# A change to a kernel

A Trainium2 kernel in Tile for eight cores. Each change is traced through the code before it is run; then its result is given, and at the end why.

## The inputs

From the reference program:

~~~python
D_MODEL = 1024
BATCH = 1
SEQ = 1024
DEPTH = 1
GRID_W = 64
N_ATT_HEADS = 8
ATT_HEAD_DIM = 64
D_ATT = N_ATT_HEADS * ATT_HEAD_DIM
WIN_H_MAX = 8
WIN_W = 16
Q_BLOCK_W = 16
KV_BLOCK_W = Q_BLOCK_W + WIN_W
N_COL_BLOCKS = GRID_W // Q_BLOCK_W
D_REC = D_MODEL
N_REC_BLOCKS = 16
REC_BLOCK = D_REC // N_REC_BLOCKS
CONV_W = 4
LRU_C = 8.0
N_DIR = 2
D_FF = 4 * D_MODEL
EPS = 1e-6
D_IN = 3 * D_ATT + 2 * D_REC + 2 * D_MODEL
SPLITS = [int(v) for v in np.cumsum([D_ATT, D_ATT, D_ATT, D_REC, D_REC, D_MODEL])]
kernel_name = "hybrid_natten_rglru_gated_encoder"
_drawn_inputs = setup_float32
def setup_float32(seed: int = 0) -> dict:
    key = jax.random.key(0)
    ks = jax.random.split(key, 20)
    f32 = jnp.float32
    nrm = lambda k, shape, fan_in: jax.random.normal(k, shape, f32) * (fan_in ** -0.5)
    x = jax.random.normal(ks[0], (BATCH, SEQ, D_MODEL), f32)
    ln1_g = 1.0 + 0.05 * jax.random.normal(ks[1], (DEPTH, D_MODEL), f32)
    w_in = nrm(ks[2], (DEPTH, D_MODEL, D_IN), D_MODEL)
    b_in = 0.02 * jax.random.normal(ks[3], (DEPTH, D_IN), f32)
    rpb = 0.02 * jax.random.normal(ks[4], (DEPTH, N_ATT_HEADS, 2 * WIN_H_MAX - 1, 2 * WIN_W - 1), f32)
    w_att_o = nrm(ks[5], (DEPTH, D_ATT, D_MODEL), D_ATT)
    conv_w = nrm(ks[6], (DEPTH, CONV_W, D_REC), CONV_W)
    conv_b = 0.02 * jax.random.normal(ks[7], (DEPTH, D_REC), f32)
    w_rg_a = nrm(ks[8], (DEPTH, N_DIR, N_REC_BLOCKS, REC_BLOCK, REC_BLOCK), REC_BLOCK)
    b_rg_a = 0.02 * jax.random.normal(ks[9], (DEPTH, N_DIR, D_REC), f32)
    w_rg_i = nrm(ks[10], (DEPTH, N_DIR, N_REC_BLOCKS, REC_BLOCK, REC_BLOCK), REC_BLOCK)
    b_rg_i = 0.02 * jax.random.normal(ks[11], (DEPTH, N_DIR, D_REC), f32)
    a_c = jax.random.uniform(ks[12], (DEPTH, N_DIR, D_REC), f32, 0.9, 0.999)
    a0 = a_c ** (1.0 / LRU_C)
    lru_lambda = jnp.log(a0) - jnp.log1p(-a0)
    w_rec_o = nrm(ks[13], (DEPTH, D_REC, D_MODEL), D_REC)
    w_out = nrm(ks[14], (DEPTH, D_MODEL, D_MODEL), D_MODEL)
    ln2_g = 1.0 + 0.05 * jax.random.normal(ks[15], (DEPTH, D_MODEL), f32)
    w_ff1 = nrm(ks[16], (DEPTH, D_MODEL, D_FF), D_MODEL)
    w_ff2 = nrm(ks[17], (DEPTH, D_FF, D_MODEL), D_FF)
    lnf_g = 1.0 + 0.05 * jax.random.normal(ks[18], (D_MODEL,), f32)
    return {"x": x, "ln1_g": ln1_g, "w_in": w_in, "b_in": b_in, "rpb": rpb,
            "w_att_o": w_att_o, "conv_w": conv_w, "conv_b": conv_b,
            "w_rg_a": w_rg_a, "b_rg_a": b_rg_a, "w_rg_i": w_rg_i, "b_rg_i": b_rg_i,
            "lru_lambda": lru_lambda, "w_rec_o": w_rec_o, "w_out": w_out,
            "ln2_g": ln2_g, "w_ff1": w_ff1, "w_ff2": w_ff2, "lnf_g": lnf_g}
def setup_float32(seed=0):
    import zlib
    import numpy as np
    out = dict(_drawn_inputs(seed))
    spreads = {}
    factors = {'rpb': 37.053, 'b_rg_a': 34.065, 'b_rg_i': 25.203}
    for name, (base, spread) in spreads.items():
        noise = np.random.default_rng([zlib.crc32(name.encode()), seed]).standard_normal(out[name].shape)
        drawn = base * np.exp(spread * noise) if base else spread * noise
        out[name] = __import__('jax').numpy.asarray(drawn.astype(out[name].dtype))
    for name, factor in factors.items():
        out[name] = (out[name] * factor).astype(out[name].dtype)
    return out
def setup_inputs():
    return {k: jnp.asarray(v).astype(jnp.bfloat16) for k, v in setup_float32(0).items()}
~~~

## The kernel

This version passes the check below.

~~~python
import concourse.bass as bass
from concourse import mybir
from concourse.masks import make_identity
from concourse.replica_groups import get_cc_xor_peer_info
BF = mybir.dt.bfloat16
F32 = mybir.dt.float32
AF = mybir.ActivationFunctionType
OP = mybir.AluOpType
AX = mybir.AxisListType
C8 = ("core_a", "core_b", "hbm")
EPS = 1e-6
KP = ((0, 1), (1, 3), (3, 5), (5, 8))
NC = 4
NEG = -1e30
def input_shard_spec():
    return {
        "x": (None, C8, None),
        "rpb": (None, C8, None, None),
        "conv_w": (None, None, C8),
        "conv_b": (None, C8),
        "w_rg_a": (None, None, C8, None, None),
        "b_rg_a": (None, None, C8),
        "w_rg_i": (None, None, C8, None, None),
        "b_rg_i": (None, None, C8),
        "lru_lambda": (None, None, C8),
        "w_ff1": (None, None, "hbm"),
        "w_ff2": (None, "hbm", None),
    }
def kernel(tc, ins, outs):
    nc = tc.nc
    G = [list(range(8))]
    V, S, T, P = nc.vector, nc.scalar, nc.tensor, nc.gpsimd
    import contextlib
    es = contextlib.ExitStack()
    with es:
        es.enter_context(tc.manual_schedule())
        wp = es.enter_context(tc.sbuf_pool(name="wp", bufs=1))
        wm = es.enter_context(tc.sbuf_pool(name="wm", bufs=1))
        keep = es.enter_context(tc.sbuf_pool(name="keep", bufs=1))
        psum = es.enter_context(tc.psum_pool(name="psum", bufs=4))
        dram = es.enter_context(tc.tile_pool(name="dram", bufs=1, space=bass.MemoryType.DRAM))
        ph1 = tc.sbuf_pool(name="ph1", bufs=1)
        p1 = ph1.__enter__()
        def bank(name):
            return psum.tile([128, 512], F32, tag="bank", name=name)
        def scbank(name):
            return psum.tile([128, 512], F32, tag="sc", bufs=4, name=name)
        def after(inst, other):
            tc.add_manual_dep(inst.ins, other.ins.name,
                              mybir.DependencyInfo(mybir.DependencyClass.Sync, mybir.DependencyReason.DATA),
                              reason="weight load pacing")
        attR = keep.tile([128, 8, 64], BF, name="attR")
        recR = keep.tile([128, 8, 128], BF, name="recR")
        gaR = keep.tile([128, 8, 128], BF, name="gaR")
        grR = keep.tile([128, 8, 128], BF, name="grR")
        xs = keep.tile([128, 1024], BF, name="xs")
        ident = keep.tile([128, 128], BF, name="ident")
        xsL = keep.tile([128, NC, 256], BF, name="xsL")
        cols = keep.tile([128, 48], F32, name="cols")
        halfc = keep.tile([128, 48], F32, name="halfc")
        ssq = keep.tile([128, 16], F32, name="ssq")
        epst = keep.tile([128, 1], F32, name="epst")
        quart = keep.tile([128, 1], F32, name="quart")
        bq8 = keep.tile([128, 1], F32, name="bq8")
        sp = keep.tile([128, 4, 2], F32, name="sp")
        n4 = keep.tile([128, 2], F32, name="n4")
        sm = keep.tile([128, 8, 4], F32, name="sm")
        fin = keep.tile([128, 16], F32, name="fin")
        pair = keep.tile([128, 64], F32, name="pair")
        quad = keep.tile([128, 128], F32, name="quad")
        rows1 = p1.tile([8, 128], BF, name="rows1")
        rows = p1.tile([48, 128], BF, name="rows")
        diagr = p1.tile([128, 128], BF, name="diagr")
        junk = p1.tile([128, 1024], BF, name="junk")
        zero = p1.tile([128, 512], BF, name="zero")
        hown = p1.tile([128, 8, 128], BF, name="hown")
        diag = p1.tile([128, 4, 128], BF, name="diag")
        wg = p1.tile([128, 4, 128], BF, name="wg")
        wqk = p1.tile([128, 8, 2, 64], BF, name="wqk")
        wv = p1.tile([128, 8, 64], BF, name="wv")
        vTs = p1.tile([128, 4, 8, 32], BF, name="vTs")
        wp2 = p1.tile([128, 1024], F32, name="wp2")
        upad = p1.tile([128, 1028], BF, name="upad")
        bias_ = [p1.tile([128, 1552], BF, name=f"bias{h}") for h in range(2)]
        bias = [b[:, 0:1536].rearrange("p (n k) -> p n k", n=4) for b in bias_]
        qT = p1.tile([128, 1024], BF, name="qT")
        kT = p1.tile([128, 1024], BF, name="kT")
        vsb = p1.tile([128, 4, 4, 64], BF, name="vsb")
        prs = [p1.tile([128, 384], BF, name=f"pr{i}") for i in range(4)] + [bias_[0][:, i * 384:(i + 1) * 384] for i in range(4)]
        pTs = [p1.tile([128, 2, 3, 128], BF, name=f"pT{i}") for i in range(4)]
        st = [p1.tile([128, 384], F32, name=f"st{i}") for i in range(4)]
        attT = p1.tile([128, 512], BF, name="attT")
        ta = [p1.tile([128, 1024], F32, name=f"ta{d}") for d in range(2)]
        ti = [p1.tile([128, 1024], BF, name=f"ti{d}") for d in range(2)]
        a2 = [p1.tile([128, 1024], F32, name=f"a2{d}") for d in range(2)]
        wu = p1.tile([128, 1024], BF, name="wu")
        mu = [p1.tile([128, 1024], BF, name=f"mu{d}") for d in range(2)]
        uc = p1.tile([128, 1024], BF, name="uc")
        gy = p1.tile([128, 1024], BF, name="gy")
        rec = p1.tile([128, 1024], BF, name="rec")
        wi = [p1.tile([128, 8, 128], BF, name=f"wi{s}") for s in range(4)]
        hT = [p1.tile([128, 8, 128 * (b - a)], BF, name=f"hT{a}") for a, b in KP]
        gt = [junk, p1.tile([128, 1024], BF, name="gt1")]
        watt = wm.tile([128, 4, 1024], BF, name="watt", offset=0)
        wrec = wm.tile([128, 8, 1024], BF, name="wrec", offset=8192)
        wout = wm.tile([128, 8, 1024], BF, name="wout", offset=24576)
        w1 = [wp.tile([128, 8, 512], BF, name=f"w1_{m}") for m in range(4)]
        tb = dram.tile([4, 16, 15, 32], BF, name="tb")
        neg = rec[0:64, 0:480]
        V.memset(neg, NEG)
        V.memset(epst[:], EPS)
        V.memset(rows[:], 0.0)
        V.memset(zero[:], 0.0)
        V.memset(quart[:], 0.25)
        V.memset(upad[:, 0:2], 0.0)
        V.memset(upad[:, 1026:1028], 0.0)
        nc.scalar.dma_start(out=xs[:], in_=ins["x"][0])
        nc.scalar.dma_start(out=rows1[:], in_=ins["ln1_g"][0].rearrange("(a c) -> a c", c=128))
        pid = nc.sync.partition_id()
        make_identity(nc, ident[:])
        S.activation(fin[:, 0:1], epst[:], AF.Sqrt)
        w_in = ins["w_in"][0].rearrange("(k p) c -> p k c", p=128)
        w_big = w_in[:, :, 1536:5632].rearrange("p k (s c) -> p k s c", s=4)
        w_qkv = w_in[:, :, 0:1536].rearrange("p k (s c) -> p k s c", s=3)
        b_in = ins["b_in"]
        bqkv = b_in[:, 0:1536].rearrange("o (s c) -> o s c", s=3)
        nc.sync.dma_start(out=wi[0][:], in_=w_big[:, :, 0, bass.ds(pid * 128, 128)])
        for s in range(2):
            nc.sync.dma_start(out=wqk[:, :, s, :], in_=w_qkv[:, :, s, bass.ds(pid * 64, 64)])
        nc.gpsimd.dma_start(out=tb[:].rearrange("n c d k -> (n c) (d k)"), in_=neg)
        nc.sync.dma_start(out=rows[1:5, :], in_=b_in[0, 1536:5632].rearrange("(s c) -> s c", s=4)[:, bass.ds(pid * 128, 128)])
        nc.sync.dma_start(out=rows[0:1, :].rearrange("o (s c) -> o s c", s=2), in_=bqkv[:, 0:2, bass.ds(pid * 64, 64)])
        nc.sync.dma_start(out=rows[32:33, :].rearrange("o (s c) -> o s c", s=2),
                          in_=bqkv[:, 2, bass.ds(pid * 64, 64)].unsqueeze(1).broadcast_to([1, 2, 64]))
        ccm = tc.collective(
            replica_groups=G, sems=8,
            shared_outs=[t[:] for t in hT] + [attR[:], recR[:], gaR[:], grR[:]])
        cc = ccm.__enter__()
        nc.gpsimd.dma_start(out=rows[9:10, :], in_=ins["conv_b"][:])
        nc.gpsimd.dma_start(out=rows[10:12, :], in_=ins["b_rg_a"][0])
        nc.gpsimd.dma_start(out=rows[12:14, :], in_=ins["b_rg_i"][0])
        tap = tb[:]
        rp = ins["rpb"][0, 0]
        def tbap(off, dims):
            return bass.AP(tensor=tap.tensor, offset=tap.offset + off, ap=dims)
        def rpap(off, dims):
            return bass.AP(tensor=rp.tensor, offset=rp.offset + off, ap=dims)
        CS, NS = 480, 7680
        for n in (1, 2):
            nc.sync.dma_start(out=tbap(n * NS, [[CS + 1, 16], [32, 15], [1, 16]]),
                              in_=rpap(7, [[0, 16], [31, 15], [1, 16]]))
        nc.sync.dma_start(out=tbap(0, [[32, 15], [CS, 8], [1, 16]]),
                          in_=rpap(15, [[31, 15], [-1, 8], [1, 16]]))
        nc.sync.dma_start(out=tbap(8 * CS, [[CS + 1, 8], [32, 15], [1, 16]]),
                          in_=rpap(7, [[0, 8], [31, 15], [1, 16]]))
        nc.sync.dma_start(out=tbap(3 * NS + 8, [[CS + 1, 8], [32, 15], [1, 16]]),
                          in_=rpap(7, [[0, 8], [31, 15], [1, 16]]))
        nc.sync.dma_start(out=tbap(8 * CS + 3 * NS + 16, [[32, 15], [CS, 8], [1, 16]]),
                          in_=rpap(7, [[31, 15], [-1, 8], [1, 16]]))
        wb = scbank("warm")
        for _ in range(6):
            T.matmul(wb[:], zero[:, 0:128], zero[:], start=True, stop=True)
        pst1 = psum.tile([128, 8], BF, tag="sc", bufs=4, name="pst1")
        T.transpose(pst1[:], rows1[:], ident[0:8, 0:8])
        T.matmul(wb[:], zero[:, 0:128], zero[:], start=True, stop=True)
        S.activation(junk[:, 0:512], xs[:, 0:512], AF.Square, accum_out=ssq[:, 0:1])
        V.scalar_tensor_tensor(hown[:, 4:8, :].rearrange("p a b -> p (a b)"), xs[:, 512:1024], 1.0, xs[:, 512:1024],
                               OP.mult, OP.mult, accum_out=ssq[:, 7:8])
        V.tensor_tensor(ssq[:, 0:1], ssq[:, 0:1], ssq[:, 7:8], OP.add)
        S.activation(ssq[:, 1:2], ssq[:, 0:1], AF.Sqrt, scale=1.0 / 1024, bias=epst[:])
        V.tensor_copy(cols[:, 16:24], pst1[:])
        nc.scalar.dma_start(out=rows[14:16, :], in_=ins["lru_lambda"][0])
        nc.scalar.dma_start(out=rows[24:32, :], in_=ins["ln2_g"][0].rearrange("(a c) -> a c", c=128))
        nc.scalar.dma_start(out=rows[5:9, :], in_=ins["conv_w"][0])
        V.reciprocal(ssq[:, 2:3], ssq[:, 1:2])
        V.tensor_scalar(diagr[:], ident[:], ssq[:, 2:3], None, OP.mult)
        for j, (a, b) in enumerate(KP):
            ph = psum.tile([128, b - a, 128], F32, tag="sc", bufs=4, name=f"ph{j}")
            for k in range(a, b):
                T.matmul(ph[:, k - a, :], xs[:, k * 128:(k + 1) * 128], diagr[:], start=True, stop=True)
            V.tensor_tensor(hown[:, a:b, :], ph[:],
                            cols[:, 16 + a:16 + b].unsqueeze(2).broadcast_to([128, b - a, 128]), OP.mult)
            inc = cc.remote_dma_broadcast_einops(
                hT[j][:], hown[:, a:b, :].rearrange("p k f -> p (k f)"),
                remote_sem=cc.sems[j], repeat="R p f -> S p R f")
        gathered = cc.last_trigger
        P.memset(wg[:], 0.0)
        for b in range(2):
            for gi, nm in enumerate(("w_rg_a", "w_rg_i")):
                nc.gpsimd.dma_start(
                    out=wg[b * 64:(b + 1) * 64, 2 * gi:2 * gi + 2, b * 64:(b + 1) * 64],
                    in_=ins[nm][0][:, b].rearrange("d c e -> c d e"),
                )
        V.memset(bias_[0][:], NEG)
        V.memset(bias_[1][:], NEG)
        def bload(h):
            for rl in range(8):
                R = 8 * h + rl
                rs = min(max(R - 4, 0), 8)
                k0, d0 = rs - 4 * h, rs - R + 7
                bl = nc.gpsimd.dma_start(
                    out=bias[h][(7 - rl) * 16:(8 - rl) * 16, :, k0 * 32:(k0 + 8) * 32],
                    in_=tap[:, :, d0:d0 + 8, :].rearrange("n c d k -> c n (d k)"),
                )
            return bl
        wb2 = scbank("warm2")
        for _ in range(7):
            T.matmul(wb2[:], zero[:, 0:128], zero[:], start=True, stop=True)
        bias0 = bload(0)
        bload(1)
        for j in range(4):
            cc.wait_inc(cc.sems[j], inc, acquire=[hT[j][:]])
        def hblk(k, r):
            j = [a <= k < b for a, b in KP].index(True)
            kk = k - KP[j][0]
            return hT[j][:, r, kk * 128:(kk + 1) * 128]
        def zmm(ps, w, k, n):
            return T.matmul(ps[:].rearrange("p (a b) -> p a b", a=4), w, hblk(k, slice(4 * n, 4 * n + 4)),
                            start=(k == 0), stop=(k == 7))
        def constants():
            pst = psum.tile([128, 48], BF, tag="sc", bufs=4, name="pst")
            T.transpose(pst[:], rows[:], ident[0:48, 0:48])
            V.tensor_copy(cols[:, 0:16], pst[:, 0:16])
            V.tensor_copy(cols[:, 24:48], pst[:, 24:48])
            V.tensor_scalar(halfc[:, 0:16], cols[:, 0:16], 0.5, None, OP.mult)
            V.tensor_scalar(bq8[:], cols[:, 0:1], 0.125, None, OP.mult)
            lam = cols[:, 14:16]
            V.tensor_scalar(sp[:, 0], lam, -1.0, 0.0, OP.mult, OP.max)
            V.scalar_tensor_tensor(sp[:, 1], lam, -1.0, lam, OP.mult, OP.min)
            for j in range(4):
                V.tensor_scalar(diag[:, j, :], ident[:], cols[:, 5 + j:6 + j], None, OP.mult)
            S.activation(sp[:, 1], sp[:, 1], AF.Exp)
            S.activation(sp[:, 2], sp[:, 1], AF.Ln, bias=1.0)
            V.tensor_tensor(sp[:, 3], sp[:, 0], sp[:, 2], OP.add)
            V.tensor_scalar(n4[:], sp[:, 3], -4.0, None, OP.mult)
            S.activation(fin[:, 1:2], epst[:], AF.Tanh)
        Ms = [lambda k: wi[0][:, k, :], lambda k: wqk[:, k].rearrange("p s c -> p (s c)")]
        zps = [[bank(f"z{m}{n}") for n in range(2)] for m in range(2)]
        for a, b in KP:
            for m in range(2):
                for n in range(2):
                    for k in range(a, b):
                        zmm(zps[m][n], Ms[m](k), k, n)
            if b == 3:
                constants()
        stream = []
        def ld(out, in_, extra=None):
            d = nc.sync.dma_start(out=out, in_=in_)
            if len(stream) >= 4:
                after(d, stream[-4])
            if extra is not None:
                after(d, extra)
            stream.append(d)
            return d
        ld(wv[:], w_qkv[:, :, 2, bass.ds(pid * 64, 64)], gathered)
        for s in range(1, 4):
            ld(wi[s][:], w_big[:, :, s, bass.ds(pid * 128, 128)], bias0 if s == 2 else None)
        for t, nm, kt in ((watt, "w_att_o", 4), (wrec, "w_rec_o", 8), (wout, "w_out", 8)):
            v = ins[nm][0].rearrange("(k p) c -> p k c", p=128)
            for k in range(kt):
                ld(t[:, k], v[:, k])
        xv = ins["x"][0].rearrange("(c t) w -> t c w", c=NC)
        for n in range(4):
            ld(xsL[n * 32:(n + 1) * 32], xv[:, :, n * 256:(n + 1) * 256])
        v1 = ins["w_ff1"][0].rearrange("(k p) c -> p k c", p=128)
        for n in range(2):
            V.tensor_scalar(upad[:, 2 + n * 512:2 + (n + 1) * 512], zps[0][n][:], cols[:, 1:2], None, OP.add)
        for n in range(2):
            sl = slice(n * 512, (n + 1) * 512)
            V.tensor_scalar(kT[64:128, sl], zps[1][n][64:128, :], cols[64:128, 0:1], None, OP.add)
        for n in range(2):
            sl = slice(n * 512, (n + 1) * 512)
            for par in range(2):
                S.activation(qT[par * 64:(par + 1) * 64, sl].rearrange("p (m r c) -> p r m c", m=4, r=8)[:, ::-1, par::2],
                             zps[1][n][0:64, :].rearrange("p (r m c) -> p r m c", r=8, m=4)[:, :, par::2], AF.Identity,
                             bias=bq8[0:64], scale=0.125)
            S.activation(kT[0:64, sl], zps[1][n][64:128, :], AF.Identity, bias=cols[64:128, 0:1])
        for n in range(2):
            cb = bank(f"cv{n}")
            for j in range(4):
                T.matmul(cb[:], diag[:, j, :], upad[:, n * 512 + j:n * 512 + j + 512], start=(j == 0), stop=(j == 3))
            V.tensor_scalar(uc[:, n * 512:(n + 1) * 512], cb[:], cols[:, 9:10], None, OP.add)
        vps = scbank("vT")
        def vproj(ks):
            for k in ks:
                for n in range(2):
                    T.matmul(vps[n * 64:(n + 1) * 64, :].rearrange("p (a b) -> p a b", a=4), wv[:, k, :],
                             hblk(k, slice(4 * n, 4 * n + 4)),
                             start=(k == 0), stop=(k == 7), tile_position=(0, n * 64))
        cstart = [0, 8, 24, 32]
        sc = {}
        def scores(i0):
            for i in (i0, i0 + 1):
                h, n = divmod(i, 4)
                sc[i] = scbank(f"sc{i}")
                c0 = cstart[n]
                d = slice((n % 2) * 64, (n % 2 + 1) * 64)
                kv = kT[d].rearrange("p (r c) -> p r c", c=64)[:, 4 * h:4 * h + 12, c0:c0 + 32]
                T.matmul(sc[i][:, 0:384].rearrange("p (a b) -> p a b", b=32), qT[d, i * 128:(i + 1) * 128], kv,
                         start=True, stop=True)
        def rmax(i):
            h, n = divmod(i, 4)
            V.tensor_tensor_reduce(st[i % 4][:], sc[i][:, 0:384], bias[h][:, n, :], -1.0, 3e38, OP.add, OP.min,
                                   sm[:, i, 0:1])
        def expo(i):
            S.activation(prs[i][:], st[i % 4][:], AF.Exp, bias=sm[:, i, 0:1], scale=-1.0, accum_out=sm[:, i, 1:2])
        def norm(i):
            V.reciprocal(sm[:, i, 2:3], sm[:, i, 1:2])
            V.tensor_scalar(prs[i][:], prs[i][:], sm[:, i, 2:3], None, OP.mult)
        avs = {}
        def pv(i0):
            h, n0 = divmod(i0, 4)
            if n0 == 0:
                avs[h] = scbank(f"av{h}")
            for t in range(3):
                for n in (n0, n0 + 1):
                    T.matmul(avs[h][(n % 2) * 64:(n % 2 + 1) * 64, (n // 2) * 128:(n // 2 + 1) * 128],
                             vsb[:, h + t, n, :], pTs[2 * h + n // 2][:, n % 2, t, :],
                             start=(t == 0), stop=(t == 2), tile_position=(0, (n % 2) * 64))
        def attout(h):
            V.tensor_scalar(
                attT[:, h * 256:(h + 1) * 256].rearrange("p (r n c) -> p n r c", r=8, n=2)[:, :, ::-1],
                avs[h][:, 0:256].rearrange("p (n r c) -> p n r c", n=2, r=8), cols[:, 32:33], None, OP.add)
        gps = {}
        def gmm(gi, d, n):
            gp = gps[gi, d, n] = bank(f"g{gi}{d}{n}")
            T.matmul(gp[:], wg[:, 2 * gi + d, :], uc[:, n * 512:(n + 1) * 512], start=True, stop=True)
        def gact(gi, d):
            for n in range(2):
                S.activation((ta, ti)[gi][d][:, n * 512:(n + 1) * 512], gps[gi, d, n][:], AF.Tanh,
                             bias=halfc[:, 10 + 2 * gi + d:11 + 2 * gi + d], scale=0.5)
        def zpart(ps, w, n, ks):
            for k in ks:
                zmm(ps, w[:, k, :], k, n)
        def zhalf(w, n, name, get=bank):
            ps = get(name)
            zpart(ps, w, n, range(8))
            return ps
        def clamp(d):
            V.tensor_scalar(ta[d][:], ta[d][:], 1.0, None, OP.min)
        def square(d):
            P.tensor_tensor(a2[d][:], ta[d][:], ta[d][:], OP.mult)
        hdir = [rec, ti[1]]
        def rmul(d):
            V.tensor_tensor(wu[:], ti[d][:], mu[d][:], OP.mult)
        def rscan(d):
            if d == 0:
                V.tensor_tensor_scan(hdir[d][:], ta[d][:], wu[:], 0.0, OP.mult, OP.add)
            else:
                V.tensor_tensor_scan(hdir[d][:, ::-1], ta[d][:, ::-1], wu[:, ::-1], 0.0, OP.mult, OP.add)
        def ptr(j):
            ptp[j] = psum.tile([128, 2, 3, 128], BF, tag="sc" if j < 2 else "bank", bufs=4, name=f"ptp{j}")
            for i in range(2):
                for t in range(3):
                    T.transpose(ptp[j][:, i, t, :], prs[2 * j + i][:, t * 128:(t + 1) * 128], ident[:])
        def ptc(j):
            (S.copy if j < 2 else V.tensor_copy)(pTs[j][:], ptp[j][:])
        ptp = {}
        def decay(d):
            S.activation(ta[d][:], ta[d][:], AF.Exp, bias=n4[:, d:d + 1], scale=n4[:, d:d + 1])
        def sqrtm(d):
            S.activation(mu[d][:], a2[d][:], AF.Sqrt, bias=quart[:], scale=-0.25)
        def gate_out(g, n, ps, col):
            S.activation(g[:, n * 512:(n + 1) * 512], ps[:], AF.Tanh, bias=halfc[:, col:col + 1], scale=0.5)
        def gact1(gi, d, n):
            S.activation((ta, ti)[gi][d][:, n * 512:(n + 1) * 512], gps[gi, d, n][:], AF.Tanh,
                         bias=halfc[:, 10 + 2 * gi + d:11 + 2 * gi + d], scale=0.5)
        for n in range(2):
            for gi in range(2):
                gmm(gi, 0, n)
                gact1(gi, 0, n)
            vproj(range(0, 2) if n == 0 else range(2, 8))
        decay(0)
        vv = vps[:].rearrange("p (r c) -> p r c", c=64)
        V.tensor_copy(vTs[:, 0::3].rearrange("p n r c -> p r n c"), vv.rearrange("p r (n c) -> p r n c", n=2))
        for n in (1, 2):
            V.tensor_copy(vTs[:, n], vv[:, :, cstart[n]:cstart[n] + 32])
        for n in range(2):
            gmm(0, 1, n)
        gact(0, 1)
        scores(0)
        for n in range(2):
            gmm(1, 1, n)
        gact(1, 1)
        decay(1)
        clamp(0)
        square(0)
        rmax(0)
        rmax(1)
        scores(2)
        vtp = [psum.tile([128, 2, 4, 64], BF, tag="bank", name=f"vtp{b}") for b in range(2)]
        for gl in range(2):
            for n in range(4):
                for b in range(2):
                    T.transpose(vtp[b][:, gl, n, :],
                                vTs[b * 64:(b + 1) * 64, n, gl * 4:gl * 4 + 4, :].rearrange("p r c -> p (r c)"),
                                ident[b * 64:(b + 1) * 64, b * 64:(b + 1) * 64])
        expo(0)
        expo(1)
        rmax(2)
        rmax(3)
        expo(2)
        expo(3)
        for b in range(2):
            V.tensor_copy(vsb[:, 2 * b:2 * b + 2], vtp[b][:])
        clamp(1)
        square(1)
        V.scalar_tensor_tensor(ti[0][:], ti[0][:], 1.0, uc[:], OP.add, OP.mult)
        P.tensor_tensor(wp2[:], ti[1][:], uc[:], OP.mult)
        P.tensor_tensor(ti[1][:], wp2[:], uc[:], OP.add)
        for d in range(2):
            sqrtm(d)
        yps = [zhalf(wi[1], 0, "zy0")]
        V.reciprocal(sm[:, 0:4, 2], sm[:, 0:4, 1])
        def scale(eng, i):
            if eng is P:
                P.tensor_tensor(prs[i][:], prs[i][:], sm[:, i, 2:3].broadcast_to([128, 384]), OP.mult)
            else:
                eng.tensor_scalar(prs[i][:], prs[i][:], sm[:, i, 2:3], None, OP.mult)
        scale(V, 0)
        scale(V, 1)
        scale(P, 2)
        scale(P, 3)
        P.tensor_tensor(pair[:], ident[:, 0:64], ident[:, 64:128], OP.add)
        for q in range(4):
            P.tensor_tensor(quad[:, q * 32:(q + 1) * 32], pair[:, 0:32], pair[:, 32:64], OP.add)
        yps.append(bank("zy1"))
        scores(4)
        for i in (4, 5):
            rmax(i)
            expo(i)
        zpart(yps[1], wi[1], 1, range(0, 4))
        scores(6)
        for i in (6, 7):
            rmax(i)
            expo(i)
        zpart(yps[1], wi[1], 1, range(4, 8))
        rmul(0)
        rscan(0)
        gap = [zhalf(wi[2], n, f"zga{n}") for n in range(2)]
        rmul(1)
        V.reciprocal(sm[:, 4:8, 2], sm[:, 4:8, 1])
        for i in range(4, 7):
            scale(P, i)
        rscan(1)
        for n in range(2):
            S.activation(gy[:, n * 512:(n + 1) * 512], yps[n][:], AF.Gelu_apprx_tanh, bias=cols[:, 2:3])
        gr = [zhalf(wi[3], 0, "zgr0", scbank)]
        for j in range(2):
            ptr(j)
            ptc(j)
        gr.append(zhalf(wi[3], 1, "zgr1", scbank))
        for n in range(2):
            gate_out(gt[1], n, gr[n], 4)
        for n in range(2):
            gate_out(gt[0], n, gap[n], 3)
        scale(V, 7)
        V.tensor_tensor(rec[:], rec[:], ti[1][:], OP.add)
        V.tensor_tensor(rec[:], rec[:], gy[:], OP.mult)
        for j in range(2, 4):
            ptr(j)
            ptc(j)
        for i in (0, 2):
            pv(i)
        attout(0)
        for i in (4, 6):
            pv(i)
        attout(1)
        def a2a(dst, src, sem):
            return cc.remote_dma_broadcast_einops(
                dst[:], src[:].rearrange("p (s f) -> p s f", s=8), remote_sem=cc.sems[sem],
                rearrange="R p S f -> S p R f")
        i4 = a2a(recR, rec, 4)
        i7 = a2a(grR, gt[1], 7)
        gr_trigger = cc.last_trigger
        i6 = a2a(gaR, gt[0], 6)
        i5 = a2a(attR, attT, 5)
        for m in range(4):
            for kq in range(4):
                ld(w1[m][:, 2 * kq:2 * kq + 2], v1[:, 2 * kq:2 * kq + 2, m * 512:(m + 1) * 512],
                   {(0, 0): gr_trigger, (0, 2): cc.last_trigger}.get((m, kq)))
        cc.wait_inc(cc.sems[4], i4, acquire=[recR[:]])
        cc.wait_inc(cc.sems[6], i6, acquire=[gaR[:]])
        cc.wait_inc(cc.sems[7], i7, acquire=[grR[:]])
        cc.wait_inc(cc.sems[5], i5, acquire=[attR[:]])
        ccm.__exit__(None, None, None)
        ph1.__exit__(None, None, None)
        p2 = es.enter_context(tc.sbuf_pool(name="p2", bufs=1, reuse_waits="tile"))
        w2 = [p2.tile([128, 4, 1024], BF, name=f"w2_{g}") for g in range(4)]
        lnq = p2.tile([128, 256], BF, name="lnq")
        attK = p2.tile([128, 4, 128], BF, name="attK")
        mix = p2.tile([128, 8, 128], BF, name="mix")
        t1 = [p2.tile([128, 256], F32, name=f"t1{g}") for g in range(4)]
        t2 = [p2.tile([128, 256], F32, name=f"t2{g}") for g in range(2)]
        x2 = p2.tile([128, NC, 256], F32, name="x2")
        x2b = p2.tile([128, NC, 256], BF, name="x2b")
        x2T = p2.tile([128, 8, 128], BF, name="x2T")
        junk2 = p2.tile([128, NC, 256], BF, name="junk2")
        act = p2.tile([128, 16, 128], BF, name="act")
        actp = p2.tile([128, 16, 128], BF, name="actp")
        x2Tp = p2.tile([128, 8, 128], BF, name="x2Tp")
        pps = p2.tile([128, NC, 256], BF, name="pps")
        ppr = p2.tile([128, NC, 256], BF, name="ppr")
        allow = p2.tile([128, 8, 1024], BF, name="allo")
        minew = p2.tile([128, 1024], BF, name="mine")
        allo = [allow[32 * c:32 * c + 32] for c in range(NC)]
        mine = [minew[32 * c:32 * c + 32] for c in range(NC)]
        y = p2.tile([128, NC, 256], F32, name="y")
        yl = p2.tile([128, NC, 256], F32, name="yl")
        ob = p2.tile([128, NC, 256], BF, name="ob")
        c2m = tc.collective(replica_groups=G, shared_outs=[allow[:]] + [x2Tp[:], ppr[:]], sems=8)
        c2 = c2m.__enter__()
        def swap(dst, src, sem):
            for arm in tc.SwitchCoreId([mybir.EngineType.Pool], n=128):
                peer = get_cc_xor_peer_info(arm.logical, 1, node_id_4=arm.node_id_4)
                back = get_cc_xor_peer_info(arm.logical ^ 1, 1, node_id_4=arm.node_id_4)
                c2.remote_dma(dst, src, remote_sem=sem, pid=peer.peer_pid,
                              routing_id=peer.peer_routing_id, dma_engine_mask=peer.peer_dma_mask)
                c2.wait_inc(sem, bin(back.peer_dma_mask).count("1"), acquire=[dst])
        rls = [p2.tile([128, 512], BF, name=f"rl{i}") for i in range(2)]
        v2 = ins["w_ff2"][0].rearrange("(k p) c -> p k c", p=128)
        for g in range(4):
            for k in range(4):
                ld(w2[g][:, k], v2[:, 4 * g + k])
        for n in range(4):
            ld(lnq[n * 32:(n + 1) * 32], ins["lnf_g"][n * 256:(n + 1) * 256].unsqueeze(0).broadcast_to([32, 256]))
        ar = attR[:].rearrange("p (k b) f -> p k b f", b=2)
        kr = attK[:].rearrange("p k (x n c) -> p k x n c", x=4, n=2)
        po = [bank(f"po{c}")[:, 0:256] for c in range(NC)]
        def chunk(ps, lhsT, rhs, c, start, stop):
            for n in range(4):
                T.matmul(ps[n * 32:(n + 1) * 32], lhsT[:, c * 32:(c + 1) * 32], rhs[:, n * 256:(n + 1) * 256],
                         start=start, stop=stop, tile_position=(0, n * 32))
        for g in range(4):
            yr = scbank(f"yr{g}")
            for m in (2 * g, 2 * g + 1):
                for k in range(8):
                    T.matmul(yr[:, (m % 2) * 128:(m % 2 + 1) * 128], wrec[:, k, m * 128:(m + 1) * 128], recR[:, k, :],
                             start=(k == 0), stop=(k == 7))
            V.scalar_tensor_tensor(t1[g][:], grR[:, 2 * g:2 * g + 2].rearrange("p a b -> p (a b)"), 1.0,
                                   yr[:, 0:256], OP.add, OP.mult)
            if g == 1:
                for hp in range(2):
                    for n in range(2):
                        V.tensor_copy(kr[hp * 64:(hp + 1) * 64, :, :, n, :],
                                      ar[n * 64:(n + 1) * 64, :, hp, :].rearrange("p k (x c) -> p k x c", c=16))
        for g in range(4):
            ya = scbank(f"ya{g}")
            for m in (2 * g, 2 * g + 1):
                for k in range(4):
                    T.matmul(ya[:, (m % 2) * 128:(m % 2 + 1) * 128], watt[:, k, m * 128:(m + 1) * 128], attK[:, k, :],
                             start=(k == 0), stop=(k == 3))
            V.scalar_tensor_tensor(t2[g % 2][:], gaR[:, 2 * g:2 * g + 2].rearrange("p a b -> p (a b)"), 1.0,
                                   ya[:, 0:256], OP.add, OP.mult)
            V.tensor_tensor(mix[:, 2 * g:2 * g + 2].rearrange("p a b -> p (a b)"), t1[g][:], t2[g % 2][:], OP.add)
        def x2head(c):
            V.scalar_tensor_tensor(x2b[:, c], po[c], 0.5, xsL[:, c], OP.mult, OP.add)
        def x2trans(c):
            px = psum.tile([128, 2, 128], BF, tag="sc", bufs=4, name=f"px{c}")
            for q in range(2):
                T.transpose(px[:, q, :], x2b[:, c, q * 128:(q + 1) * 128], ident[:])
            V.tensor_tensor(x2T[:].rearrange("p (n c) t -> p c n t", n=4)[:, :, :, c * 32:(c + 1) * 32],
                            px[:].rearrange("p c (n t) -> p c n t", n=4),
                            cols[:, 24:32].rearrange("p (n c) -> p c n", n=4).unsqueeze(3).broadcast_to([128, 2, 4, 32]),
                            OP.mult)
        def pok(c, ks):
            for k in ks:
                chunk(po[c], mix[:, k, :], wout[:, k, :], c, k == 0, k == 7)
        for c in range(2):
            pok(c, range(0, 4))
        for c in range(2):
            pok(c, range(4, 6))
        pok(2, range(0, 4))
        for c in range(2):
            pok(c, range(6, 8))
            x2head(c)
        pok(2, range(4, 8))
        x2head(2)
        x2trans(0)
        x2trans(1)
        for c in range(2):
            V.scalar_tensor_tensor(x2[:, c], po[c], 0.5, xsL[:, c], OP.mult, OP.add)
        pok(3, range(8))
        x2head(3)
        x2trans(2)
        fb0 = [bank(f"f0{g}") for g in range(2)]
        def ff1_part(g, tok):
            for mi in range(4):
                for k in range(8):
                    T.matmul(fb0[g][:, mi * 128 + tok.start:mi * 128 + tok.stop], w1[g][:, k, mi * 128:(mi + 1) * 128],
                             x2T[:, k, tok], start=(k == 0), stop=(k == 7))
        ff1_part(0, slice(0, 64))
        x2trans(3)
        ff1_part(1, slice(0, 64))
        ff1_part(0, slice(64, 128))
        ff1_part(1, slice(64, 128))
        swap(x2Tp[:], x2T[:], c2.sems[4])
        for c in range(2, 4):
            V.scalar_tensor_tensor(x2[:, c], po[c], 0.5, xsL[:, c], OP.mult, OP.add)
        for c in range(NC):
            S.activation(junk2[:, c], x2[:, c], AF.Square, accum_out=ssq[:, 3 + c:4 + c])
        korder = range(8)
        for who, (xt, at) in enumerate(((x2T, act), (x2Tp, actp))):
            for mg in range(4):
                fb = fb0[mg] if who == 0 and mg < 2 else bank(f"f{who}{mg}")
                for mi in range(0 if who == 0 and mg < 2 else 4):
                    for k in korder:
                        T.matmul(fb[:, mi * 128:(mi + 1) * 128], w1[mg][:, k, mi * 128:(mi + 1) * 128], xt[:, k, :],
                                 start=(k == 0), stop=(k == 7))
                rl_ = rls[mg % 2]
                S.activation(rl_[:], fb[:], AF.Relu)
                V.tensor_tensor(at[:, 4 * mg:4 * mg + 4].rearrange("p a b -> p (a b)"), rl_[:], rl_[:], OP.mult)
                if who == 0 and mg == 1:
                    psq = scbank("psq")
                    T.matmul(psq[:, 0:4], quad[:], ssq[:, 3:7], start=True, stop=True)
                    V.tensor_scalar(fin[:, 4:8], psq[:, 0:4], 1.0 / 1024, EPS, OP.mult, OP.add)
                    V.reciprocal(fin[:, 8:12], fin[:, 4:8])
        for c in range(NC):
            pp = bank(f"pp{c}")[:, 0:256]
            for k in range(16):
                chunk(pp, actp[:, k, :], w2[k // 4][:, k % 4, :], c, k == 0, k == 15)
            S.copy(pps[:, c], pp)
            if c % 2:
                swap(ppr[:, c - 1:c + 1], pps[:, c - 1:c + 1], c2.sems[5 + c // 2])
        def finish(c):
            parts = 2 if c == NC - 1 else 1
            psf = scbank(f"psf{c}")
            for h in range(parts):
                T.matmul(psf[:, 0:1], quad[:], ssq[:, 8 + c + h:9 + c + h], start=(h == 0), stop=(h == parts - 1))
            S.activation(fin[:, c:c + 1], psf[:, 0:1], AF.Sqrt, scale=1.0 / 1024, bias=epst[:])
            V.reciprocal(fin[:, 12 + c:13 + c], fin[:, c:c + 1])
            if c == NC - 2:
                S.activation(ob[:, c], yl[:, c], AF.Copy, scale=fin[:, 12 + c:13 + c])
            else:
                V.tensor_scalar(ob[:, c], yl[:, c], fin[:, 12 + c:13 + c], None, OP.mult)
            sems = [c2.sems[c], c2.sems[7]][0:parts]
            wid = 1024 // parts
            for arm in tc.SwitchCoreId([mybir.EngineType.Pool], n=128):
                r = arm.logical % 8
                if r == 0:
                    total = 0
                    for q in range(1, 8):
                        peer = get_cc_xor_peer_info(arm.logical + q, q, node_id_4=arm.node_id_4)
                        total += bin(peer.peer_dma_mask).count("1")
                    for h in range(parts):
                        c2.wait_inc(sems[h], total * 4 // parts, acquire=[allo[c][:, :, h * wid:(h + 1) * wid]])
                else:
                    peer = get_cc_xor_peer_info(arm.logical, r, node_id_4=arm.node_id_4)
                    for n in range(4):
                        c2.remote_dma(allo[c][:, r, n * 256:(n + 1) * 256], ob[n * 32:(n + 1) * 32, c],
                                      remote_sem=sems[n * parts // 4], pid=peer.peer_pid,
                                      routing_id=peer.peer_routing_id, dma_engine_mask=peer.peer_dma_mask)
            for n in range(4):
                (P if c < NC - 1 else V).tensor_copy(mine[c][:, n * 256:(n + 1) * 256], ob[n * 32:(n + 1) * 32, c])
            orow = outs[0][0].rearrange("(r c t) w -> c t r w", r=8, c=NC)[c]
            with tc.If(pid == 0):
                nc.sync.dma_start(out=orow[:, 0], in_=mine[c])
                for h in range(parts):
                    nc.sync.dma_start(out=orow[:, 1:8, h * wid:(h + 1) * wid], in_=allo[c][:, 1:8, h * wid:(h + 1) * wid])
        S.activation(fin[:, 0:1], epst[:], AF.Sqrt)
        for c in range(NC):
            V.scalar_tensor_tensor(x2[:, c], ppr[:, c], fin[:, 8 + c:9 + c], x2[:, c], OP.mult, OP.add)
            parts = 2 if c == NC - 1 else 1
            for h in range(parts):
                pf = bank(f"pf{c}{h}")[:, 0:256]
                hs = slice(h * 128, 256 if parts == 1 else (h + 1) * 128)
                for k in range(16):
                    for n in range(4):
                        T.matmul(pf[n * 32:(n + 1) * 32, hs], act[:, k, c * 32:(c + 1) * 32],
                                 w2[k // 4][:, k % 4, n * 256 + hs.start:n * 256 + hs.stop],
                                 start=(k == 0), stop=(k == 15), tile_position=(0, n * 32))
                    if c and (parts, h, k) in ((1, 0, 10), (2, 1, 2)):
                        finish(c - 1)
                V.scalar_tensor_tensor(y[:, c, hs], pf[:, hs], fin[:, 8 + c:9 + c], x2[:, c, hs], OP.mult, OP.add)
                S.activation(junk2[:, c, hs], y[:, c, hs], AF.Square, accum_out=ssq[:, 8 + c + h:9 + c + h])
                V.tensor_tensor(yl[:, c, hs], y[:, c, hs], lnq[:, hs], OP.mult)
        finish(3)
        c2m.__exit__(None, None, None)
~~~

## The check

Each version is built for the chip and then run in the instruction-level simulator with its race detector on. The run must end, and the outputs must be finite and agree with the reference within bounds. A version can fail by a data race, a semaphore race, a deadlock, NaN or inf, wrong values, a read of memory that it has not written, or a refusal by the build. The simulator fills memory that was never written with NaN and refuses most reads of bytes that still belong to an earlier tile. Tile gives a tile its slot at its first write; tiles of one tag take their slots in the order in which the code first writes them, while other ready work may be reordered; a deadlock over slots is found when the kernel is built.

## Change 1, to the kernel above

~~~diff
--- before.py
+++ after.py
@@ -9,7 +9,7 @@
 AX = mybir.AxisListType
 C8 = ("core_a", "core_b", "hbm")
 EPS = 1e-6
-KP = ((0, 1), (1, 3), (3, 5), (5, 8))
+KP = ((0, 1), (1, 2), (2, 4), (4, 6), (6, 8))
 NC = 4
 NEG = -1e30
 def input_shard_spec():
@@ -132,8 +132,9 @@
         nc.sync.dma_start(out=rows[0:1, :].rearrange("o (s c) -> o s c", s=2), in_=bqkv[:, 0:2, bass.ds(pid * 64, 64)])
         nc.sync.dma_start(out=rows[32:33, :].rearrange("o (s c) -> o s c", s=2),
                           in_=bqkv[:, 2, bass.ds(pid * 64, 64)].unsqueeze(1).broadcast_to([1, 2, 64]))
+        PS = (0, 1, 2, 3, 8)
         ccm = tc.collective(
-            replica_groups=G, sems=8,
+            replica_groups=G, sems=9,
             shared_outs=[t[:] for t in hT] + [attR[:], recR[:], gaR[:], grR[:]])
         cc = ccm.__enter__()
         nc.gpsimd.dma_start(out=rows[9:10, :], in_=ins["conv_b"][:])
@@ -182,7 +183,7 @@
                             cols[:, 16 + a:16 + b].unsqueeze(2).broadcast_to([128, b - a, 128]), OP.mult)
             inc = cc.remote_dma_broadcast_einops(
                 hT[j][:], hown[:, a:b, :].rearrange("p k f -> p (k f)"),
-                remote_sem=cc.sems[j], repeat="R p f -> S p R f")
+                remote_sem=cc.sems[PS[j]], repeat="R p f -> S p R f")
         gathered = cc.last_trigger
         P.memset(wg[:], 0.0)
         for b in range(2):
@@ -208,8 +209,8 @@
             T.matmul(wb2[:], zero[:, 0:128], zero[:], start=True, stop=True)
         bias0 = bload(0)
         bload(1)
-        for j in range(4):
-            cc.wait_inc(cc.sems[j], inc, acquire=[hT[j][:]])
+        for j in range(len(KP)):
+            cc.wait_inc(cc.sems[PS[j]], inc, acquire=[hT[j][:]])
         def hblk(k, r):
             j = [a <= k < b for a, b in KP].index(True)
             kk = k - KP[j][0]
@@ -241,7 +242,7 @@
                 for n in range(2):
                     for k in range(a, b):
                         zmm(zps[m][n], Ms[m](k), k, n)
-            if b == 3:
+            if b == 4:
                 constants()
         stream = []
         def ld(out, in_, extra=None):
@@ -255,13 +256,17 @@
         ld(wv[:], w_qkv[:, :, 2, bass.ds(pid * 64, 64)], gathered)
         for s in range(1, 4):
             ld(wi[s][:], w_big[:, :, s, bass.ds(pid * 128, 128)], bias0 if s == 2 else None)
+        late = []
         for t, nm, kt in ((watt, "w_att_o", 4), (wrec, "w_rec_o", 8), (wout, "w_out", 8)):
             v = ins[nm][0].rearrange("(k p) c -> p k c", p=128)
             for k in range(kt):
-                ld(t[:, k], v[:, k])
+                if nm == "w_out" and k >= 6:
+                    late.append((t[:, k], v[:, k]))
+                else:
+                    ld(t[:, k], v[:, k])
         xv = ins["x"][0].rearrange("(c t) w -> t c w", c=NC)
         for n in range(4):
-            ld(xsL[n * 32:(n + 1) * 32], xv[:, :, n * 256:(n + 1) * 256])
+            late.append((xsL[n * 32:(n + 1) * 32], xv[:, :, n * 256:(n + 1) * 256]))
         v1 = ins["w_ff1"][0].rearrange("(k p) c -> p k c", p=128)
         for n in range(2):
             V.tensor_scalar(upad[:, 2 + n * 512:2 + (n + 1) * 512], zps[0][n][:], cols[:, 1:2], None, OP.add)
@@ -388,11 +393,11 @@
         rmax(0)
         rmax(1)
         scores(2)
-        vtp = [psum.tile([128, 2, 4, 64], BF, tag="bank", name=f"vtp{b}") for b in range(2)]
+        vtp = psum.tile([128, 2, 2, 4, 64], BF, tag="bank", name="vtp")
         for gl in range(2):
             for n in range(4):
                 for b in range(2):
-                    T.transpose(vtp[b][:, gl, n, :],
+                    T.transpose(vtp[:, b, gl, n, :],
                                 vTs[b * 64:(b + 1) * 64, n, gl * 4:gl * 4 + 4, :].rearrange("p r c -> p (r c)"),
                                 ident[b * 64:(b + 1) * 64, b * 64:(b + 1) * 64])
         expo(0)
@@ -402,7 +407,7 @@
         expo(2)
         expo(3)
         for b in range(2):
-            V.tensor_copy(vsb[:, 2 * b:2 * b + 2], vtp[b][:])
+            V.tensor_copy(vsb[:, 2 * b:2 * b + 2], vtp[:, b])
         clamp(1)
         square(1)
         V.scalar_tensor_tensor(ti[0][:], ti[0][:], 1.0, uc[:], OP.add, OP.mult)
@@ -439,7 +444,7 @@
         rscan(0)
         gap = [zhalf(wi[2], n, f"zga{n}") for n in range(2)]
         rmul(1)
-        V.reciprocal(sm[:, 4:8, 2], sm[:, 4:8, 1])
+        V.reciprocal(sm[:, 4:7, 2], sm[:, 4:7, 1])
         for i in range(4, 7):
             scale(P, i)
         rscan(1)
@@ -454,8 +459,9 @@
             gate_out(gt[1], n, gr[n], 4)
         for n in range(2):
             gate_out(gt[0], n, gap[n], 3)
+        V.reciprocal(sm[:, 7:8, 2], sm[:, 7:8, 1])
+        V.tensor_tensor(rec[:], rec[:], ti[1][:], OP.add)
         scale(V, 7)
-        V.tensor_tensor(rec[:], rec[:], ti[1][:], OP.add)
         V.tensor_tensor(rec[:], rec[:], gy[:], OP.mult)
         for j in range(2, 4):
             ptr(j)
@@ -471,6 +477,8 @@
                 dst[:], src[:].rearrange("p (s f) -> p s f", s=8), remote_sem=cc.sems[sem],
                 rearrange="R p S f -> S p R f")
         i4 = a2a(recR, rec, 4)
+        for i, (o_, i_) in enumerate(late):
+            ld(o_, i_, cc.last_trigger if i == 0 else None)
         i7 = a2a(grR, gt[1], 7)
         gr_trigger = cc.last_trigger
         i6 = a2a(gaR, gt[0], 6)
~~~

### Trace

1. The diff, hunk by hunk.
   - `KP` goes from four chunks to five: (0,1),(1,2),(2,4),(4,6),(6,8). This touches the `hT` tiles, the `ph{j}` tiles of tag "sc", and `hown` slices.
   - `PS = (0, 1, 2, 3, 8)` and `sems=9`: the gather's semaphore indices.
   - `remote_sem=cc.sems[PS[j]]`, and the wait loop over `len(KP)` with the same mapping.
   - `if b == 4: constants()`: moves the constants block within the z matmuls.
   - `late`: takes `wout` rows k = 6, 7 and the four `xsL` loads out of the early stream.
   - `vtp`: two PSUM tiles of tag "bank" become one `[128, 2, 2, 4, 64]` tile; its transposes and copies are reindexed.
   - `sm` reciprocals: `4:8` splits into `4:7` and a later `7:8`; `scale(V, 7)` moves after the `rec` add.
   - The `late` loads are issued after `i4`, the first one tied to `cc.last_trigger`.

2. Chunks. `hT` names use a = 0, 1, 2, 4, 6, all distinct, with widths 128, 128, 256, 256, 256. Their sum is 1024 columns, as before, so SBUF does not grow. `hblk`: k=0 gives j=0, kk=0; k=3 gives j=2, kk=1; k=7 gives j=4, kk=1, column 128:256 of a 256-wide tile. In bounds. `shared_outs` iterates `hT`, so all five tiles are announced.

3. Do the five `ph` tiles get slots? Tag "sc" has four. First writes in order: warm in slot 0, pst1 in 1, ph0 in 2, ph1 in 3, ph2 in 0, ph3 in 1, ph4 in 2, warm2 in 3, pst in 0. ph2 needs warm finished: its last matmul precedes on TensorE and it has no reader. ph3 needs pst1, released by `V.tensor_copy(cols[:, 16:24], pst1[:])`, which comes before the ph loop on VectorE. ph4 needs ph0, released by the VectorE multiply for j=0. No cycle. Each `ph` is at most 2*128*4 = 1024 bytes, inside one bank.

4. Semaphores. The sends use indices 0, 1, 2, 3, 8 and the waits use the same five. The all-to-alls use 4, 7, 6, 5. With `sems=9`, index 8 exists. No two transfers share an index. `inc` comes from the last loop trip and is used for every wait; could a 128-wide chunk increment differently from a 256-wide one? The earlier split already had widths 128, 256, 256 and 384 under one `inc`, and the send form is unchanged, so width does not enter. The second collective still asks for eight. Closed.

5. Z matmuls and constants. k runs 0; 1; 2,3; 4,5; 6,7 for each of the four z banks, with start only at k=0 and stop only at k=7. `b == 4` is true exactly once, in chunk (2,4). `pst` lies in another bank than the z groups, so no accumulation bit of theirs is cleared. `cols` and `bq8` are written before the VectorE and ScalarE users after the z loop. Closed.

6. Late loads. `late` holds `wout[:, 6]`, `wout[:, 7]` and four `xsL` quarters: six entries. The readers are `pok(c, range(6, 8))`, `pok(2, range(4, 8))`, `pok(3, range(8))`, `x2head` and the `x2` sums, all in the second phase, later in code, on the same tiles. Does the dependency on the `i4` trigger close a cycle? The trigger needs `rec`, which needs `wi[1]`, loaded earlier on the sync stream, and gates and scans that use no late tile. The `wi` loads precede the late ones on that queue. `w1` loads follow. `after(d, stream[-4])` points to earlier loads only. The loop reuses `i` but not `i4`; nested functions take `i` as a parameter. Closed.

7. `vtp` size. 2*2*4*64 = 1024 bf16 elements, 2048 bytes, exactly one bank per partition. Slots of tag "bank": one fewer tile than before. vtp, zy0, zy1, zga0 take four slots; zga1 reuses vtp's, released by the two `vsb` copies, which stand before `rmul(0)` on VectorE and need only the transposes. No slot deadlock.

8. `vtp` writers. The call is `T.transpose(vtp[:, b, gl, n, :], vTs[b * 64:(b + 1) * 64, n, ...], ident[b * 64:(b + 1) * 64, ...])`. The input has 64 partitions and 4*32 = 128 columns; the output is 128 partitions by 64 columns. For b=0 the operands start at SBUF partition 0, so the transpose runs on rows 0-63 of the array. For b=1 they start at partition 64, so it runs on rows 64-127. These are different row tiles.
   First trips, in TensorE order: gl=0, n=0, b=0 writes bytes 0-127 of the bank; gl=0, n=0, b=1 writes bytes 1024-1151 of the same bank. A middle trip, gl=1, n=0: bytes 512-639, then 1536-1663. Last, gl=1, n=3: bytes 896-1023, then 1920-2047. All cover all four quadrants. Sixteen writes alternate between the two row tiles, with `b` innermost.

9. Does anything order these pairs? Bytes are disjoint, so no data dependency exists, and both run on TensorE, so only queue order holds. The Trainium skill's PSUM page says different row tiles cannot access the same bank at the same time, that nothing in the ISA restricts it, and that software must synchronize them; it reports two TensorE writes from different row tiles into one bank and quadrant raising the collision error. The tensor engine page says matmuls on different row groups start about 4 ns apart and run concurrently. In-order starts therefore do not separate them. Tile's bank serialization covers pairs of two engines; for two TensorE instructions it gives queue order only, which suffices except across row tiles.

10. Test against the removed form: with `vtp[b]` there were two tiles, so each row tile had its own bank. Similarly, `scores` uses row tiles 0 and 64 but allocates a `scbank` per `i`. The transposes in `ptr` and `x2trans` use all 128 partitions, a single row tile. `vproj`, `pv` and `chunk` share a bank only across column tiles with `(0, n * 64)` and the like, which is allowed. So the merged `vtp` is the only place where two row tiles meet in one bank. The suspicion stands.

11. Remaining hunks. `sm[:, 4:7, 2]` is written before `scale(P, i)` for i = 4, 5, 6; `sm[:, 7:8, 2]` is written before `scale(V, 7)`, both after `expo(7)` in code. `rec` add, then gy multiply, keep their order; `prs[7]` is scaled before `ptr(3)`. Same engine and operand kinds as before. Closed.

12. Weighing. The chunk split, the ninth semaphore, the late loads and the reciprocal split close. The merged `vtp` puts adjacent, unordered TensorE writes from row tiles 0 and 64 into one bank and all quadrants, on every schedule since TensorE order is fixed. Finite wrong values are secondary; the forecast is a PSUM bank conflict reported as a race at these transposes. The remaining doubt is whether the check models this pair.

Verdict before the run: it fails with a data race (chance of passing: 12 in 100).

### Result

The version failed with a data race.

~~~text
concourse.bass_interp.WorkerRaceCondition: Worker process crashed during simulation: 1 (exit code 1), 2 (exit code 1), 3 (exit code 1), 4 (exit code 1), 5 (exit code 1), 6 (exit code 1), 7 (exit code 1), 8 (exit code 1)
Worker 1 raised bass_rust.PsumBankConflict: PSUM bank conflict (core 0): PE WRITE(vtp_462) and the earlier PE WRITE(vtp_462) both use PSUM bank 6, partitions 0-31, and nothing orders them: the earlier instruction is PE instruction #186 and engine PE is only synchronized with PE instructions through #170. PSUM collision: two Tensor Engine matmuls from different row tiles (stationary operands at SBUF partitions 0 and 64, tiling mode 64x128) write the same PSUM bank quadrant (partitions 0-127 and 0-127) without ordering. The PE array runs different row tiles of one tiling mode concurrently; on tr [cut]
Prior Instruction I-463 :  PE Matmult wait:S[Activation_88]>=18 out=[dt.bfloat16@vtp_462_set:[[1024, 128], [1, 64]]] in=[dt.bfloat16@ident_118_set:[[128, 64], [1, 64]], dt.bfloat16@vTs_142_set:[[1024, 64], [1, 128]]] start_tensor_calc=True stop_tensor_calc=True is_transpose=True tile_size=(64, 128) tile_position=(0, 0) ldweights=False  layer=timed_kernel
Current Instruction I-464 :  PE Matmult out=[dt.bfloat16@vtp_462_set+512:[[1024, 128], [1, 64]]] in=[dt.bfloat16@ident_118_set+8256:[[128, 64], [1, 64]], dt.bfloat16@vTs_142_set+65536:[[1024, 64], [1, 128]]] start_tensor_calc=True stop_tensor_calc=True is_transpose=True tile_size=(64, 128) tile_position=(64, 0) ldweights=False  layer=timed_kernel
Prior Instruction Traceback:
File "kernel.py", line 400, in kernel
T.transpose(vtp[:, b, gl, n, :],
~~~

## Trying a fix

Steps 8 and 9 found this fault: I-463 at `vtp_462` and I-464 at `+512` elements (byte 1024) are the first b=0 and b=1 writes, stationary partitions 0 and 64, in PSUM bank 6. Each row tile needs its own bank again; step 10 found no other such place.

~~~diff
--- before.py
+++ after.py
@@ -394,9 +394,9 @@
         rmax(1)
         scores(2)
-        vtp = psum.tile([128, 2, 2, 4, 64], BF, tag="bank", name="vtp")
+        vtp = [psum.tile([128, 2, 4, 64], BF, tag="bank", name=f"vtp{b}") for b in range(2)]
         for gl in range(2):
             for n in range(4):
                 for b in range(2):
-                    T.transpose(vtp[:, b, gl, n, :],
+                    T.transpose(vtp[b][:, gl, n, :],
                                 vTs[b * 64:(b + 1) * 64, n, gl * 4:gl * 4 + 4, :].rearrange("p r c -> p (r c)"),
                                 ident[b * 64:(b + 1) * 64, b * 64:(b + 1) * 64])
@@ -408,5 +408,5 @@
         expo(3)
         for b in range(2):
-            V.tensor_copy(vsb[:, 2 * b:2 * b + 2], vtp[:, b])
+            V.tensor_copy(vsb[:, 2 * b:2 * b + 2], vtp[b][:])
         clamp(1)
         square(1)
~~~

Two live tiles never share a bank, so the row tiles at partitions 0 and 64 no longer meet. Tag "bank" again holds vtp0, vtp1, zy0, zy1; zga0 and zga1 reuse the vtp slots after the two `vsb` copies, as in the passing kernel. The other hunks stay. Their five gather chunks, ninth semaphore and late loads lie partly beyond the stop of the first run, so a fault hidden there is the remaining risk, a small one. Chance of passing: 91 in 100.

The patched version passed the check.

The pass confirms that a bank for each row tile closes the conflict; the patched version was not run on a chip. The patch cures the fault by placement and adds no wait between the transposes of the two row tiles. It gives up one part of the change, the packing of both `vtp` halves into one bank, and keeps the others. No run tested the chunk split, the ninth semaphore, the late loads or the `sm` split alone. The code shows no second place to mend.

## Why change 1 failed

The deciding rule stands in the Trainium skill's PSUM page: TensorE writes from different row tiles of one tiling mode may not meet in one bank quadrant at the same time, disjoint bytes or not, and software must order them. Before the change, a tile for each `b` protected these lines. The same fault is to be expected on a chip: that page reports error 1004 at four or more fp32 columns per matmul, and each transpose here writes the width of 32. These exact transposes were not run on a chip.

The trace in hindsight. Step 8 decided it, by finding that the two `b` values are row tiles 0 and 64 writing one bank; step 9 showed that nothing but queue order separates them. Step 10's claim that this is "the only place" holds: `scores` takes a bank for each `i`, and the other shared banks are split by column tile or use one row tile. Step 12's doubt whether the check models this pair is settled by the first run. The patched version differs from the failing one only at `vtp` and passed, so the check found no fault in the other hunks taken together.

To carry over. When a change merges PSUM tiles written by TensorE, compare the start partitions of the SBUF operands: writes from different row tiles of one tiling mode into one quadrant of a bank need separate banks or explicit ordering, even when their bytes are disjoint.
